# A change to a kernel

A Trainium2 kernel in raw Bass. Each change is traced through the code before it is run; then its result is given, and at the end why.

## The inputs

From the reference program:

~~~python
D_MODEL = 1024
BATCH = 1
SEQ = 1024
DEPTH = 1
D_MIX = D_MODEL
D_CONV = D_MIX // 2
CONV_GROUPS = 8
CONV_WIDTH = 31
D_HGRN = D_MIX - D_CONV
HGRN_HEADS = 4
HGRN_HEAD_DIM = D_HGRN // HGRN_HEADS
HGRN_CHUNK = 64
D_IN = 2 * D_CONV + 4 * D_HGRN
PEER_HEADS = 8
PEER_KEY_DIM = 256
PEER_N_KEYS = 128
PEER_N_EXPERTS = PEER_N_KEYS * PEER_N_KEYS
PEER_TOPK = 16
PEER_BLOCK = 128
EPS = 1e-6
kernel_name = "hybrid_conv_hgrn2_peer_block"
_drawn_inputs = setup_inputs
def setup_inputs(seed: int = 0) -> dict:
    key = jax.random.key(seed)
    ks = jax.random.split(key, 16)
    f32 = jnp.float32
    nrm = lambda k, shp, sc: jax.random.normal(k, shp, f32) * sc
    return {
        "x": jax.random.normal(ks[0], (BATCH, SEQ, D_MODEL), f32),
        "norm_mix_g": 1.0 + nrm(ks[1], (DEPTH, D_MODEL), 0.02),
        "w_in": nrm(ks[2], (DEPTH, D_MODEL, D_IN), D_MODEL ** -0.5),
        "conv_w": nrm(ks[3], (DEPTH, CONV_WIDTH, D_CONV), CONV_WIDTH ** -0.5),
        "conv_b": nrm(ks[4], (DEPTH, D_CONV), 0.02),
        "conv_norm_g": 1.0 + nrm(ks[5], (DEPTH, D_CONV), 0.02),
        "conv_norm_b": nrm(ks[6], (DEPTH, D_CONV), 0.02),
        "hgrn_lb_logits": nrm(ks[7], (DEPTH + 1, D_HGRN), 0.1),
        "hgrn_norm_g": 1.0 + nrm(ks[8], (DEPTH, D_HGRN), 0.02),
        "w_out": nrm(ks[9], (DEPTH, D_MIX, D_MODEL), D_MIX ** -0.5),
        "norm_ffn_g": 1.0 + nrm(ks[10], (DEPTH, D_MODEL), 0.02),
        "peer_w_query": nrm(ks[11], (DEPTH, D_MODEL, PEER_HEADS * PEER_KEY_DIM), D_MODEL ** -0.5),
        "peer_sub_keys": nrm(ks[12], (DEPTH, PEER_HEADS, 2, PEER_N_KEYS, PEER_KEY_DIM // 2),
                             (PEER_KEY_DIM // 2) ** -0.5),
        "peer_u": nrm(ks[13], (DEPTH, PEER_N_EXPERTS, D_MODEL), D_MODEL ** -0.5),
        "peer_v": nrm(ks[14], (DEPTH, PEER_N_EXPERTS, D_MODEL), 0.5),
        "final_norm_g": 1.0 + nrm(ks[15], (D_MODEL,), 0.02),
    }
def setup_inputs(seed=0):
    import zlib
    import numpy as np
    out = dict(_drawn_inputs(seed))
    spreads = {}
    factors = {}
    for name, (base, spread) in spreads.items():
        noise = np.random.default_rng([zlib.crc32(name.encode()), seed]).standard_normal(out[name].shape)
        drawn = base * np.exp(spread * noise) if base else spread * noise
        out[name] = __import__('jax').numpy.asarray(drawn.astype(out[name].dtype))
    for name, factor in factors.items():
        out[name] = (out[name] * factor).astype(out[name].dtype)
    return out
~~~

## The kernel

This version passes the check below. Parts that the changes do not touch are left out, as marked.

~~~python
from contextlib import ExitStack
import concourse.bass as bass
from concourse import mybir
from concourse.bass import IndirectOffsetOnAxis, ds
P = 128
T = 1024
D = 1024
TB = T // P
KC = D // P
HALF = 512
NH = T // HALF
CG = 4
# ... lines 13 to 16 left out
LEVELS = 6
# ... lines 18 to 32 left out
BASE = 1
# ... lines 34 to 57 left out
class Ring:
# ... lines 59 to 65 left out
    def high(self, act, s, turn):
        act.wait_ge(self.w_in[s], 16 * turn + 16)
        act.activation(self.wh[:, s, :], self.wf[:, s, :], ACT.Copy, scale=WS)
        act.activation(self.wf[:, s, :], self.wf[:, s, :], ACT.Copy, scale=WS).then_inc(self.w_hi, 1)
    def high_part(self, act, s, turn):
        act.wait_ge(self.w_in[s], 16 * turn + 16)
        act.activation(self.wh[:, s, :], self.wf[:, s, :], ACT.Copy, scale=WS).then_inc(self.w_hi, 1)
# ... lines 73 to 96 left out
class NormSplit:
    def __init__(self, done, turn, src, scaled, small, psum, banks, ident, gain, xh, xl):
        self.first = TB * turn
        self.src, self.scaled, self.psum, self.banks = src, scaled, psum, banks
# ... lines 101 to 107 left out
    def out(self, t, u):
        return slice(4 * u, 4 * u + 4), slice(t * P, (t + 1) * P)
    def bank(self, t, u):
        return self.psum[:, self.banks[(2 * t + u) % 4], :]
# ... lines 112 to 119 left out
    def high(self, act, t):
        for u in range(2):
            k, cols = self.out(t, u)
            act.wait_ge(self.tp_done, 2 * (self.first + t) + u + 1)
            act.activation(self.xh[:, k, cols], self.bank(t, u).rearrange("p (k n) -> p k n", k=4),
                           ACT.Copy).then_inc(self.hi_ok, 1)
# ... lines 126 to 135 left out
    def low(self, dve, t):
        for u in range(2):
            k, cols = self.out(t, u)
            dve.wait_ge(self.hi_ok, 2 * (self.first + t) + u + 1)
            dve.tensor_tensor(self.xl[:, k, cols], self.bank(t, u).rearrange("p (k n) -> p k n", k=4),
                              self.xh[:, k, cols], ALU.subtract).then_inc(self.lo_ok, 1)
    def transpose(self, pe, t):
        pe.wait_ge(self.scaled_done, self.first + t + 1)
        for u in range(2):
            if t >= 2:
                pe.wait_ge(self.lo_ok, 2 * (self.first + t - 2) + u + 1)
            for j in range(4):
                last = pe.transpose(self.bank(t, u)[:, j * P:(j + 1) * P],
# ... lines 149 to 153 left out
def hybrid_block(nc, x, const_f, const_b, const_m, const_e, params, mix_g, ffn_g, w_stream, w_v, w_out, w_q,
                 keys, u_t, u_rows, v_t, final_g, out, gates, acts, normed):
    top = ExitStack()
    with top:
        def sb(ctx, name, shape, dt):
            return ctx.enter_context(nc.sbuf_tensor(name, shape, dt))
        def sems(name):
            return top.enter_context(nc.semaphore(name))
        psum = top.enter_context(nc.psum_tensor("psum", [P, 8, HALF], F32))
# ... lines 163 to 209 left out
        with ExitStack() as inner:
            queries(nc, inner, sb, sems, psum, xh, xl, ring_q, q_mm, w_q, ring_u, u_t, keys, scores)
# ... lines 212 to 217 left out
class Head:
# ... lines 219 to 221 left out
        at = flat.shape[1] - 4 * size
        self.vh = flat[:, 0:at].bitcast(BF16).rearrange("p (s c n) -> p s c n", s=2, c=CPG)
        self.gt = flat[:, at:at + 2 * size].rearrange("p (s b c t) -> p s b c t", s=2, c=CPG, t=GT)
        self.at = flat[:, at + 2 * size:at + 4 * size].rearrange("p (s c n) -> p s c n", s=2, c=CPG)
# ... lines 226 to 242 left out
    def high_weight(self, act, c):
        act.wait_ge(self.w_ok, c + 1)
        act.activation(self.w_first[0][:, c, :], self.at[:, 0, c, :], ACT.Copy).then_inc(self.w_hi, 1)
# ... lines 246 to 255 left out
    def load_piece(self, sp, g, i):
        n = TD // GT // PIECES
        b = slice(i * n, (i + 1) * n)
# ... lines 259 to 264 left out
def mixer(nc, ctx, sb, sems, norms, psum, x, x_in, gain_in, spare, small, region_x, y, region_k, region_w, ident, group_mean, stat, const_b, const_m,
# ... lines 266 to 268 left out
    spread_rows = [slice(P // 4 * q, P // 4 * q + NSTAT) for q in range(4)]
# ... lines 270 to 274 left out
    val = region_w[:, CG:2 * CG, :].rearrange("p a (b n) -> p (a b) n", b=2)
    glu = sb(ctx, "glu", [P, CG, PAD + T], F32)
    gte = sb(ctx, "gte", [P, CG, T], F32)
    restart = sb(ctx, "restart", [P, T], BF16)
    cm = sb(ctx, "cm", [P, (LEVELS + 1) * P], I32)
    hg_flat = sb(ctx, "hg_rest", [P, 6 * CG * P], F32)
    wo_raw = hg_flat[:, 0:2 * D].rearrange("p (s n) -> p s n", s=2)
    wo_h = hg_flat[:, 2 * D:3 * D].bitcast(F16).rearrange("p (s n) -> p s n", s=2)
    wo_l = spare[:, :].bitcast(F16).rearrange("p (s n) -> p s n", s=2)
    wo_in = [sems(f"wo_in{i}") for i in range(2)]
    wo_out = [sems(f"wo_out{i}") for i in range(2)]
    wo_hi, wo_lo = sems("wo_hi"), sems("wo_lo")
    wvh, wvl = (y[:, CG + 2 * i:CG + 2 * i + 2, :].bitcast(F16).rearrange("p a (b n) -> p (a b) n", b=4)
                for i in range(2))
    norm = NormSplit(norms, 0, y, hg_flat[:, :].rearrange("p (s n) -> p s n", s=3), small, psum, (4, 5, 6, 7), ident,
                     spare[:, :], xh, xl)
    lb, omlb = lbs[:, 0:CG], lbs[:, CG:2 * CG]
    tmp = [lbs[:, (2 + i) * CG:(3 + i) * CG] for i in range(6)]
    hgrn_gain = tmp[0]
    masks_in = sems("masks_in")
    restart_in = sems("restart_in")
    proj = [sems(f"proj{b}") for b in range(4)]
    proj_out = [sems(f"proj_out{b}") for b in range(4)]
    pad_ok = sems("pad_ok")
    lb_step = sems("lb_step")
    lb_exp = sems("lb_exp")
    ln_ok = sems("ln_ok")
    key_ok = sems("key_ok")
    conv = sems("conv")
    GATES, AS, F, Q, G = (0, 2), (1, 3), (4, 6), (6, 8), (8, 10)
    STREAM = (0, 2, 1, 3)
    BEFORE_V, V_ITEMS = F[0], KC // 2
    V_FIRST = 2 * BEFORE_V
    V_TURNS = TB // 4
    AS1_FIRST = 2 * AS[1] + 1
    def item(turn, s, before_v):
        return 2 * turn + s + (0 if before_v else V_ITEMS)
    in_glu = glu[:, :, :].rearrange("p c n -> p (c n)")[:, 0:8 * CG * P].rearrange(
        "p (i h t) -> p i h t", i=8, h=CG)
    hg_rest = hg_flat[:, :].rearrange("p (i h t) -> p i h t", i=6, h=CG)
    lev = [in_glu[:, i] for i in range(LEVELS)]
    k_end, q_beg = in_glu[:, LEVELS], in_glu[:, LEVELS + 1]
    near_k, near_q = (hg_rest[:, i] for i in range(2))
    att, k_end_t = (hg_rest[:, 2 + i] for i in range(2))
    state = [hg_rest[:, 4 + i] for i in range(2)]
# ... lines 320 to 327 stand in the diff
    def gate_half(n):
        c, h = divmod(n, NH)
        return G[0] + c // 2, c % 2, c, slice(h * HALF, (h + 1) * HALF)
    def unit(buf, n):
        c, h = divmod(n, NH)
        return buf[:, c, h * HALF:(h + 1) * HALF]
    C_BANK = SCORE[1]
    c_mm, c_ok = sems("center_mm"), sems("center_ok")
    init = sems("hg_init")
    x_sub, x_exp, q_mul = sems("x_sub"), sems("x_exp"), sems("q_mul")
    sc_mm, sc_ok = sems("sc_mm"), sems("sc_ok")
    kt_mm, kt_ok = sems("kt_mm"), sems("kt_ok")
    u_mm, s_ok, o_mm, o_ok = sems("u_mm"), sems("s_ok"), sems("o_mm"), sems("o_ok")
# ... lines 341 to 348 stand in the diff
    GATE_ITEMS = {0: (1, 0), 2: (0, 1), 4: (1, 1)}
    def bank(i):
        return psum[:, i, :].rearrange("p (h t) -> p h t", h=CG)
    def blocks(l):
        hs = CHUNK >> l
        for first in range(0, P, 2 * hs if l < BY_BLOCKS else TILE):
            if l < BY_BLOCKS:
                t = slice(first + hs, first + 2 * hs)
# ... lines 357 to 363 stand in the diff
        @blk.sync
        def _(sp):
            def load(turn, s):
                ring.load(sp, s, w_stream[ds(turn * 2 + s, 1), :, :])
            ring.first_load(sp, w_stream)
            for i in range(EARLY_X, TB // 2):
                load_pair(sp, y, x, x_in, i)
            sp.dma_start(cm[:, :], const_m).then_inc(masks_in, 16)
            for turn in range(1, BEFORE_V):
                for s in range(2):
                    sp.wait_ge(w_lo, BASE + item(turn, s, True) - 1)
                    ring.load(sp, s, w_stream[2 * STREAM[turn] + s:2 * STREAM[turn] + s + 1, :, :])
            def load_v(j, seen):
                sp.wait_ge(w_lo, BASE + seen)
                sp.dma_start(wf[:, j % 2, :], w_v[j, :, :]).then_inc(w_in[j % 2], 16)
            load_v(0, AS1_FIRST)
            load_v(2, AS1_FIRST + 1)
            load_v(1, AS1_FIRST + 2)
            sp.wait_ge(w_lo, BASE + AS1_FIRST + 3)
            load(BEFORE_V, 0)
            load_v(3, AS1_FIRST + 4)
            sp.wait_ge(w_lo, BASE + AS1_FIRST + 6)
            load(BEFORE_V, 1)
            with sp.Fori(BEFORE_V + 1, Q[0] + 1) as turn:
                for s in range(2):
                    sp.wait_ge(w_lo, BASE + item(turn, s, False) - 1)
                    load(turn, s)
            def put(j):
                sp.wait_ge(wo_lo, j + 1)
                sp.dma_start(stash[j, :, 0:HALF], wo_h[:, j % 2, :].bitcast(F32)).then_inc(wo_out[j % 2], 16)
                sp.dma_start(stash[KC + j, :, 0:HALF], wo_l[:, j % 2, :].bitcast(F32)).then_inc(wo_out[j % 2], 16)
            for j in range(KC):
                if j >= 2:
                    put(j - 2)
                sp.dma_start(wo_raw[:, j % 2, :], w_out[j * P:(j + 1) * P, :]).then_inc(wo_in[j % 2], 16)
            put(KC - 2)
            put(KC - 1)
            with sp.Fori(Q[0] + 1, G[0] + 1) as turn:
                for s in range(2):
                    sp.wait_ge(w_lo, BASE + item(turn, s, False) - 1)
                    load(turn, s)
            for s in range(2):
                sp.wait_ge(w_lo, BASE + item(G[0], s, False) + 1)
                ring.load(sp, s, w_stream[2 * (G[0] + 1) + s:2 * (G[0] + 1) + s + 1, :, :])
            for i in range(2):
# ... lines 409 to 418 left out
        def _(pe):
            begin(pe, proj)
            def first_turn(s, t):
                b, cols = 2 * s + t // (TB // NH), slice(t * P, (t + 1) * P)
# ... lines 423 to 429 left out
                for k in range(KC):
                    row = slice(k * P, (k + 1) * P)
# ... lines 432 to 436 left out
            def column_item(turn, s, skip):
                for h in range(NH):
                    b = 2 * s + h
                    cols = slice(h * HALF, (h + 1) * HALF)
                    pe.wait_ge(proj_out[b], BASE + skip + turn)
                    for k in range(KC):
                        row = slice(k * P, (k + 1) * P)
# ... lines 444 to 457 left out
                first_turn(0, t - AHEAD)
                if t >= AHEAD + 2:
                    first_turn(1, t - AHEAD - 2)
                norm.transpose(pe, t)
            for t in range(TB - AHEAD, TB):
                first_turn(0, t)
            for t in range(TB - AHEAD - 2, TB):
                first_turn(1, t)
            turns(1, AS[1], True)
            pe.wait_ge(w_lo, BASE + AS1_FIRST)
            column_item(AS[1], 0, 0)
            pe.wait_ge(w_lo, BASE + AS1_FIRST + 2)
            column_item(AS[1], 1, 0)
            turns(BEFORE_V, F[1], False)
            pe.wait_ge(w_lo, BASE + V_FIRST + V_ITEMS)
            for t in range(TB):
                a, cols = psum[:, t % 4, :], slice(t * P, (t + 1) * P)
                pe.wait_ge(proj_out[t % 4], BASE + F[1] + t // 4)
                for k in range(KC):
                    pe.matmul(a, xh[:, k, cols], wvh[:, k, :], start=(k == 0), stop=False)
                    pe.matmul(a, xh[:, k, cols], wvl[:, k, :], start=False, stop=False)
                    last = pe.matmul(a, xl[:, k, cols], wvh[:, k, :], start=False, stop=(k == KC - 1))
                last.then_inc(proj[t % 4], 1)
            turns(F[1], G[0], False, V_TURNS)
            begin(pe, [sc_mm, kt_mm, u_mm, o_mm])
            pe.wait_ge(init, BASE + 1)
            pe.wait_ge(conv, BASE + CG * TAPS)
            for b in range(LAST_BANK):
                pe.wait_ge(proj_out[b], BASE + G[0] + V_TURNS)
            def gate_part(n, first, end):
                turn, s, _, cols = gate_half(n)
                if first == 0:
                    pe.wait_ge(w_lo, BASE + item(turn, s, False) + 1)
                    if n:
                        pe.wait_ge(g_out, n)
                for k in range(first, end):
                    row = slice(k * P, (k + 1) * P)
                    pe.matmul(psum[:, G_BANK, :], wh[:, s, row], xh[:, k, cols], start=(k == 0), stop=False)
                    pe.matmul(psum[:, G_BANK, :], wh[:, s, row], xl[:, k, cols], start=False, stop=False)
                    last = pe.matmul(psum[:, G_BANK, :], wl[:, s, row], xh[:, k, cols], start=False,
                                     stop=(k == KC - 1))
                if end == KC:
                    last.then_inc(g_mm, 1)
            for n in range(TB):
                v_blk = val[:, n, :].rearrange("p (h t) -> p h t", h=CG)
# ... lines 503 to 514 stand in the diff
                pe.wait_ge(kt_ok, BASE + n)
                for hh in range(CG):
                    last = pe.transpose(bank(2)[:, hh, :], k_end[:, hh, :], ident)
                last.then_inc(kt_mm, 1)
                gate_part(n, 0, G_FIRST)
                pe.wait_ge(kt_ok, BASE + n + 1)
                if n == 1:
                    pe.wait_ge(proj_out[LAST_BANK], BASE + G[0] + V_TURNS)
                if n >= 2:
                    pe.wait_ge(s_ok, BASE + n - 1)
                for hh in range(CG):
# ... lines 526 to 532 stand in the diff
                pe.wait_ge(o_ok, BASE + n)
# ... lines 534 to 539 stand in the diff
                    last = pe.matmul(bank(5)[:, hh, :], state[n % 2][:, hh, :], q_beg[:, hh, :], start=False,
                                     stop=True, skip_group_check=True)
                last.then_inc(o_mm, 1)
                gate_part(n, G_SECOND, KC)
        @blk.scalar
        def _(act):
            begin(act, [ring.w_hi, *proj_out, lb_exp, ln_ok])
            def high(turn, s, before_v):
                ring.high(act, s, turn + (0 if before_v else V_ITEMS // 2))
            def slices(turn, first, body, ahead, before_v, skip=0):
                for s in range(2):
                    for h in range(NH):
                        b = 2 * s + h
                        act.wait_ge(proj[b], BASE + skip + turn + 1)
                        if body is not None:
                            body(psum[:, b, :], turn * 2 + (s - 2 * first), h).then_inc(proj_out[b], 1)
                    if s < ahead:
                        high(turn + 1, s, before_v)
            def forget(ps, c, h):
                act.activation(logf[:, ds(c, 1), h * HALF:(h + 1) * HALF], ps, ACT.Sigmoid, scale=BACK)
                return act.activation(key[:, ds(c, 1), h * HALF:(h + 1) * HALF], ps, ACT.Sigmoid, scale=-BACK)
            def gate(ps, c, h):
                return act.activation(glu[:, ds(c, 1), PAD + h * HALF:PAD + (h + 1) * HALF], ps, ACT.Sigmoid,
                                      scale=BACK)
            def silu_to(buf):
                return lambda ps, c, h: act.activation(buf[:, ds(c, 1), h * HALF:(h + 1) * HALF], ps, ACT.Silu,
                                                       scale=BACK)
            act.wait_ge(lb_step, BASE + 3)
            act.activation(tmp[2], tmp[1], ACT.Exp)
            act.activation(tmp[3], tmp[4], ACT.Exp).then_inc(lb_exp, 1)
            act.wait_ge(lb_step, BASE + 7)
            act.activation(tmp[2], lb, ACT.Sqrt)
            for i in range(TB + 2):
                if i < TB:
                    act.wait_ge(x_in[i // 2], 16)
                    norm.square(act, i)
                if 1 <= i <= TB:
                    norm.root(act, i - 1)
                if i >= 2:
                    norm.high(act, i - 2)
                if i in (2, 3):
                    ring.high(act, i - 2, 0)
            slices(GATES[0], 0, gate, 2, True)
            slices(AS[0], 0, None, 2, True)
            def high_v(j):
                act.wait_ge(w_in[j % 2], 16 * (BEFORE_V + j // 2) + 16)
                act.activation(wvh[:, 2 * j:2 * j + 2, :], wf[:, j % 2, :].rearrange("p (a n) -> p a n", a=2),
                               ACT.Copy, scale=WS)
                act.activation(wf[:, j % 2, :], wf[:, j % 2, :], ACT.Copy, scale=WS).then_inc(w_hi, 1)
# ... lines 589 to 606 left out
            for t in range(TB):
                act.wait_ge(proj[t % 4], BASE + F[1] + t // 4 + 1)
                act.activation(val[:, t, :], psum[:, t % 4, :], ACT.Copy, scale=BACK).then_inc(proj_out[t % 4], 1)
# ... lines 610 to 612 left out
                act.activation(wo_h[:, t % 2, :], wo_raw[:, t % 2, :], ACT.Copy, scale=WS)
                act.activation(wo_raw[:, t % 2, :], wo_raw[:, t % 2, :], ACT.Copy, scale=WS).then_inc(wo_hi, 1)
            act.wait_ge(lb_step, BASE + 7)
# ... lines 616 to 622 left out
            def outputs(n):
                act.wait_ge(o_mm, BASE + n + 1)
                act.activation(y[:, 4:8, ds(n * P, P)], bank(5), ACT.Copy)
                act.activation(logf[:, :, ds(n * P, P)], bank(5), ACT.Square).then_inc(o_ok, 1)
            def centered(n):
                act.wait_ge(c_mm, n + 1)
                act.activation(unit(y, n), psum[:, C_BANK, :], ACT.Copy)
                act.activation(key[:, :, ds(n * P, P)], bank(C_BANK), ACT.Square).then_inc(c_ok, 1)
            def gates(n):
                _, _, c, cols = gate_half(n)
                act.wait_ge(g_mm, n + 1)
                act.activation(gte[:, c, cols], psum[:, G_BANK, :], ACT.Copy, scale=BACK).then_inc(g_out, 1)
            def levels(n):
                b_blk = logf[:, :, ds(n * P, P)]
                if n == 0:
                    act.wait_ge(conv, BASE + CG * TAPS + CG)
                for hh in range(CG):
                    last = act.activation(k_end[:, hh, :], b_blk[:, hh, :], ACT.Exp, scale=-1.0,
                                          bias=b_blk[:, hh, P - 1:P])
                last.then_inc(x_exp, 1)
                for l in range(LEVELS):
                    hs = CHUNK >> l
                    act.wait_ge(x_sub, BASE + n * LV + (l + 1))
                    a = seg(lev[l], 2 * hs)
                    act.activation(a[:, :, :, 0:hs], a[:, :, :, 0:hs], ACT.Exp, scale=-1.0)
                    act.activation(a[:, :, :, hs:2 * hs], a[:, :, :, hs:2 * hs], ACT.Exp).then_inc(x_exp, 1)
                    if n and l == CENTER_AT:
                        centered(n - 1)
                act.wait_ge(x_sub, BASE + n * LV + LV)
                act.activation(near_k, near_q, ACT.Exp, scale=-1.0)
                act.activation(near_q, near_q, ACT.Exp).then_inc(x_exp, 1)
            def last_query(s, h):
                turn, b = Q[0] + 1, 2 * s + h
                act.wait_ge(proj[b], BASE + V_TURNS + turn + 1)
                silu_to(qry)(psum[:, b, :], turn * 2 + (s - 2 * Q[0]), h).then_inc(proj_out[b], 1)
            def last_queries():
                for s in range(2):
                    for h in range(NH):
                        if (s, h) != LAST_QUERY:
                            last_query(s, h)
                    if s == 0:
                        high(Q[0] + 2, s, False)
                levels(0)
            def decays(n, first):
                b_blk = logf[:, :, ds(n * P, P)]
                if first:
                    last_queries()
                else:
                    levels(n)
                if not first:
                    outputs(n - 1)
                    gates(n - 1)
                act.wait_ge(o_mm, BASE + n)
                act.activation(q_beg, b_blk, ACT.Exp).then_inc(x_exp, 1)
                act.wait_ge(s_ok, BASE + n)
                act.activation(decay[:, :, 0:1], b_blk[:, :, P - 1:P], ACT.Exp).then_inc(x_exp, 1)
                for l in range(BY_BLOCKS):
# ... lines 680 to 686 stand in the diff
                if n in GATE_ITEMS:
                    slot, turn = GATE_ITEMS[n]
                    ring.high_part(act, slot, first_g + turn)
# ... lines 690 to 699 stand in the diff
                decays(n, n == 0)
            centered(TB - 1)
            outputs(TB - 1)
            gates(TB - 1)
        @blk.gpsimd
        def _(pool):
            begin(pool, [ring.w_lo, pad_ok, key_ok])
            def low(turn, s, before_v):
                ring.low(pool, s, item(turn, s, before_v))
            pool.memset(glu[:, :, 0:PAD], 0.0).then_inc(pad_ok, 1)
            pool.dma_start(restart[:, :], const_b[:, P * 8:P * 8 + T]).then_inc(restart_in, 16)
            for s in range(2):
                ring.low(pool, s, s)
            pool.wait_ge(restart_in, 16)
            pool.memset(restart[:, :].rearrange("p (b i) -> p b i", i=P)[:, :, CHUNK:CHUNK + 1],
                        1.0).then_inc(pad_ok, 1)
            def low_v(j, at):
                pool.wait_ge(w_hi, BASE + at + 1)
                pool.tensor_tensor(wvl[:, 2 * j:2 * j + 2, :], wf[:, j % 2, :].rearrange("p (a n) -> p a n", a=2),
                                   wvh[:, 2 * j:2 * j + 2, :], ALU.subtract).then_inc(w_lo, 1)
            with pool.Fori(1, AS[1]) as turn:
                for s in range(2):
                    low(turn, s, True)
            ring.low(pool, 0, AS1_FIRST - 1)
            low_v(0, AS1_FIRST)
            ring.low(pool, 1, AS1_FIRST + 1)
            low_v(2, AS1_FIRST + 2)
            low_v(1, AS1_FIRST + 3)
            ring.low(pool, 0, AS1_FIRST + 4)
            low_v(3, AS1_FIRST + 5)
            ring.low(pool, 1, AS1_FIRST + 6)
            with pool.Fori(BEFORE_V + 1, F[1] + 1) as turn:
                for s in range(2):
                    low(turn, s, False)
            for j in range(KC):
                pool.wait_ge(wo_hi, j + 1)
                pool.tensor_tensor(wo_l[:, j % 2, :], wo_raw[:, j % 2, :], wo_h[:, j % 2, :],
                                   ALU.subtract).then_inc(wo_lo, 1)
            pool.wait_ge(lb_step, BASE + 7)
            for b in range(4):
                pool.wait_ge(proj_out[b], BASE + F[1])
            for c in range(CG):
                pool.tensor_scalar(key[:, c, :], key[:, c, :], omlb[:, c:c + 1], 1.0,
                                   ALU.mult, ALU.mult).then_inc(key_ok, 1)
            with pool.Fori(F[1] + 1, G[0]) as turn:
                for s in range(2):
                    low(turn, s, False)
            for i in range(2):
                pool.wait_ge(wo_out[i], 32 * (KC // 2))
            pool.memset(att, 0.0)
            pool.memset(near_att[:, :, :], 0.0)
            pool.memset(state[0], 0.0).then_inc(init, 1)
            ring.low(pool, 0, item(G[0], 0, False))
            pool.tensor_scalar(hgrn_gain, param("hgrn_g"), XS, None, ALU.mult)
        @blk.vector
        def _(dve):
            begin(dve, [lb_step, conv])
            dve.tensor_tensor(group_mean, ident, group_mean, ALU.subtract)
            l0, l1 = param("lb0"), param("lb1")
            dve.tensor_tensor(tmp[0], l0, l1, ALU.max).then_inc(lb_step, 1)
            dve.wait_ge(lb_step, BASE + 1)
            dve.tensor_tensor(tmp[1], l0, tmp[0], ALU.subtract).then_inc(lb_step, 1)
            dve.tensor_tensor(tmp[4], l1, tmp[0], ALU.subtract).then_inc(lb_step, 1)
            dve.wait_ge(lb_exp, BASE + 1)
            dve.tensor_tensor(tmp[5], tmp[2], tmp[3], ALU.add).then_inc(lb_step, 1)
            dve.wait_ge(lb_step, BASE + 4)
            dve.reciprocal(tmp[0], tmp[5]).then_inc(lb_step, 1)
            dve.wait_ge(lb_step, BASE + 5)
            dve.tensor_tensor(lb, tmp[2], tmp[0], ALU.mult).then_inc(lb_step, 1)
            dve.tensor_tensor(omlb, tmp[3], tmp[0], ALU.mult).then_inc(lb_step, 1)
            for i in range(TB + 2):
                if i < TB:
                    norm.mean(dve, i)
                if i == 1:
                    dve.wait_ge(gain_in, 16)
                if 1 <= i <= TB:
                    norm.scale(dve, i - 1)
                if i >= 2:
                    norm.low(dve, i - 2)
            dve.wait_ge(masks_in, 16)
            near, same = (cm[:, (LEVELS - 1 + i) * P:(LEVELS + i) * P] for i in range(2))
            dve.tensor_tensor(near, near, same, ALU.bitwise_or).then_inc(lb_step, 1)
            dve.wait_ge(lb_step, BASE + 8)
            masks = cm[:, :].rearrange("p (l t) -> p l t", t=P)
            for first in range(0, P, TILE):
                tile = slice(first, first + TILE)
                last = dve.tensor_copy(near_m[tile, :, :], masks[tile, :, tile])
            last.then_inc(lb_step, 1)
            def gated(pair, s):
                turn = AS[pair]
                for h in range(NH):
                    b = 2 * s + h
                    dve.wait_ge(proj_out[b], BASE + turn)
                    dve.wait_ge(proj[b], BASE + turn + 1)
                    a = glu[:, 2 * pair + s, PAD + h * HALF:PAD + (h + 1) * HALF]
                    dve.scalar_tensor_tensor(out=a, in0=psum[:, b, :], scalar=BACK, in1=a, op0=ALU.mult,
                                             op1=ALU.mult).then_inc(proj_out[b], 1)
            cw, cbias = param("conv_w"), param("conv_b")
            def total(c):
                return psum[:, 4 + 2 * (c % 2):6 + 2 * (c % 2), :].rearrange("p a n -> p (a n)")
            def taps(pair, start, end):
                first = pair * 2 * TAPS
# ... lines 802 to 821 left out
                if pair == 0:
                    taps(0, 1, 13)
                    gated(1, 0)
                    taps(0, 13, 17)
                    gated(1, 1)
                    taps(0, 17, PAD)
                else:
                    taps(1, 1, PAD)
                for i in range(2):
                    c = 2 * pair + i
                    dve.wait_ge(conv, BASE + first + 2 * PAD + i - 1)
                    dve.scalar_tensor_tensor(out=y[:, c, :], in0=glu[:, c, PAD:PAD + T],
                                             scalar=cw[:, c * TAPS + PAD:c * TAPS + PAD + 1], in1=total(c),
                                             op0=ALU.mult, op1=ALU.add).then_inc(conv, 1)
            dve.wait_ge(pad_ok, BASE + 2)
            for c in range(CG):
                dve.wait_ge(ln_ok, BASE + c + 1)
                dve.tensor_tensor_scan(logf[:, c, :], restart[:, :], logf[:, c, :], 0.0, ALU.mult,
                                       ALU.add).then_inc(conv, 1)
            begin(dve, [init, x_sub, q_mul, sc_ok, s_ok])
            def exponents(n):
                b_blk = logf[:, :, ds(n * P, P)]
                if n:
                    dve.wait_ge(sc_mm, BASE + n * LV)
                for l in range(LV):
                    hs = CHUNK >> l
                    bs = seg(b_blk, 2 * hs)
                    ref = bs[:, :, :, hs - 1:hs].to_broadcast([P, CG, P // (2 * hs), 2 * hs])
                    to = lev[l] if l < LEVELS else near_q
                    dve.tensor_tensor(seg(to, 2 * hs), bs, ref, ALU.subtract).then_inc(x_sub, 1)
            def intra(n):
                q_blk = qry[:, :, ds(n * P, P)]
                k_blk = key[:, :, ds(n * P, P)]
                for l in range(LEVELS):
                    hs = CHUNK >> l
                    dve.wait_ge(x_exp, BASE + n * (LV + 3) + (l + 2))
                    a = seg(lev[l], 2 * hs)[:, :, :, 0:hs]
                    dve.tensor_tensor(a, a, seg(k_blk, 2 * hs)[:, :, :, 0:hs], ALU.mult)
                    a = seg(lev[l], 2 * hs)[:, :, :, hs:2 * hs]
                    dve.tensor_tensor(a, a, seg(q_blk, 2 * hs)[:, :, :, hs:2 * hs], ALU.mult).then_inc(q_mul, 1)
                dve.wait_ge(x_exp, BASE + n * (LV + 3) + (LV + 1))
                dve.scalar_tensor_tensor(out=near_k, in0=near_k, scalar=HUGE, in1=k_blk, op0=ALU.min, op1=ALU.mult)
                dve.scalar_tensor_tensor(out=near_q, in0=near_q, scalar=TINY, in1=q_blk, op0=ALU.max,
                                         op1=ALU.mult).then_inc(q_mul, 1)
                dve.tensor_tensor(k_end, k_end, k_blk, ALU.mult).then_inc(q_mul, 1)
# ... lines 867 to 878 stand in the diff
                dve.wait_ge(u_mm, BASE + n + 1)
                dve.wait_ge(s_ok, BASE + n)
                dve.wait_ge(x_exp, BASE + n * (LV + 3) + (LV + 3))
                dve.wait_ge(o_mm, BASE + n)
                for hh in range(CG):
                    last = dve.scalar_tensor_tensor(out=state[(n + 1) % 2][:, hh, :], in0=state[n % 2][:, hh, :],
                                                    scalar=decay[:, hh, 0:1], in1=bank(4 - n % 2)[:, hh, :],
                                                    op0=ALU.mult, op1=ALU.add)
                last.then_inc(s_ok, 1)
            dve.wait_ge(conv, BASE + CG * TAPS + CG)
            for i in range(2):
                dve.wait_ge(wo_out[i], 32 * (KC // 2))
            exponents(0)
            dve.wait_ge(init, BASE + 1)
            dve.wait_ge(lb_step, BASE + 9)
            dve.wait_ge(key_ok, BASE + CG)
            for b in range(LAST_BANK):
                dve.wait_ge(proj_out[b], BASE + G[0] + V_TURNS)
            intra(0)
            exponents(1)
            states(0)
            dve.wait_ge(proj_out[LAST_BANK], BASE + G[0] + V_TURNS)
            for n in range(1, TB - 1):
                intra(n)
                exponents(n + 1)
                states(n)
            intra(TB - 1)
    return glu, gte, hg_flat, spare, hgrn_gain, wo_in
def project_out(nc, ctx, sb, sems, norms, psum, region_x, y, region_k, region_w, shared, param, spread_w, stash, ident, stat,
                x, x_in, gain_in, const_in, ffn_g, small, normed, ring, q_mm, w_q):
    glu, gte, hg_flat, spare, hgrn_gain, wo_in = shared
    h_acc = region_x
    xh, xl = halves(y)
    yh, yl = halves(region_k)
    oh, ol = halves(region_w)
    sq_hgrn, sq_conv = region_k[:, 0:CG, :], region_k[:, CG:2 * CG, :]
    scaled = hg_flat[:, :].rearrange("p (s n) -> p s n", s=3)
    gain = spare[:, :]
    QUARTERS = HALF // P
    QUARTER = P // QUARTERS
    TILES = [slice(QUARTER * q, QUARTER * (q + 1)) for q in range(QUARTERS)]
    ROWS = [slice(QUARTER * q, QUARTER * q + NSTAT) for q in range(QUARTERS)]
    spread = spread_w[:, :].rearrange("p (c n) -> p c n", n=P)
    rstd = glu[:, 1, 0:NH * P].rearrange("p (h t) -> p h t", h=NH)
    (stat_mm, root_ok, rstd_ok, spread_mm, scaled_ok, gated_ok, gate_ok, silu_ok, hi_ok, low_dve, low_pool, o_mm,
# ... lines 924 to 944 left out
    with nc.Block() as blk:
# ... lines 946 to 960 left out
        def _(pe):
# ... lines 962 to 979 left out
            def first_query(start, end):
# ... lines 981 to 986 left out
                for k in range(start, end):
                    row = slice(k * P, (k + 1) * P)
# ... lines 989 to 998 left out
            for t in range(TB):
                half = t // (TB // NH)
                rows = slice(t * P, (t + 1) * P)
# ... lines 1002 to 1004 left out
                for h in range(2):
                    i = 2 * t + h
                    cols = slice(h * HALF, (h + 1) * HALF)
# ... lines 1008 to 1032 left out
        def _(act):
            g, b = param("conv_g"), param("conv_nb")
            def high(i):
# ... lines 1036 to 1041 left out
                act.activation(at(yh, (c, h)), at(y, (c, h)), ACT.Copy,
# ... lines 1043 to 1136 left out
def queries(nc, ctx, sb, sems, psum, xh, xl, ring, q_mm, w_q, next_ring, u_t, keys, scores):
# ... lines 1138 to 1151 left out
    with nc.Block() as blk:
        @blk.sync
        def _(sp):
            sp.dma_start(kt[:, :, :], keys).then_inc(k_in, 16)
# ... lines 1156 to 1162 left out
        def _(pe):
            begin(pe, [s_mm], FOUR)
            def body(pair):
                for s in range(2):
                    pe.wait_ge(w_lo, FOUR + 2 * pair + s + 1)
                    for h in range(NH):
# ... lines 1169 to 1171 left out
                        cols = slice(h * HALF, (h + 1) * HALF)
                        pe.wait_ge(q_ok, FOUR + 4 * pair + (b - 3))
                        for k in range(KC):
                            row = slice(k * P, (k + 1) * P)
# ... lines 1176 to 1180 left out
                for s in range(2):
                    for h in range(NH):
# ... lines 1183 to 1188 left out
                        for j in range(4):
                            tokens = slice(h * HALF + j * P, h * HALF + (j + 1) * P)
# ... lines 1191 to 1199 left out
        def _(act):
            begin(act, [q_hi], FOUR)
            def body(pair, next_high):
                for s in range(2):
                    for h in range(NH):
# ... lines 1205 to 1207 left out
                        act.activation(qh[:, s, h * HALF:(h + 1) * HALF], psum[:, q_bank(pair, b), :], ACT.Copy,
                                       scale=1.0 / WS).then_inc(q_hi, 1)
                        if isinstance(pair, int) and pair == 0 and b == 0:
                            act.wait_ge(k_in, 16)
                            act.activation(kh[:, :, :], kt[:, :, :], ACT.Copy, scale=WS).then_inc(k_hi, 1)
# ... lines 1213 to 1224 left out
        def _(dve):
            begin(dve, [q_ok, s_ok], FOUR)
            def low(pair, s, h):
                b = 2 * s + h
                cols = slice(h * HALF, (h + 1) * HALF)
# ... lines 1230 to 1254 left out
def select_and_activate(nc, ctx, sb, sems, psum, scores, ident, iota16, const_b, xh, xl, ring, u_t, gates, acts, rows,
# ... lines 1256 to 1314 left out
    at = 4 * D
    row = ([work[:, r * D:(r + 1) * D] for r in range(2 * SLOT_ROWS)]
           + [flat[:, r * D:(r + 1) * D] for r in range(MANY * SLOT_ROWS)])
# ... lines 1318 to 1372 left out
    with nc.Block() as blk:
# ... lines 1374 to 1405 left out
        def _(pe):
            def unit(s, par, h):
                after(pe, a_ge, 2 * s + (h - 3))
                cols = slice(GATHERED * P + h * DHALF, GATHERED * P + (h + 1) * DHALF)
                a = psum[:, 2 * par + h, 0:DHALF]
                for n in range(KC):
                    row = slice(n * P, (n + 1) * P)
# ... lines 1413 to 1454 left out
        def _(act):
# ... lines 1456 to 1461 left out
            def pick(s, par, n, j, slot=None):
                if n is not None and j == 0:
                    after(act, step, STEPS * n - STEPS + CAND_DONE)
                    act.activation(sc[:, :, :], scores[:, ds(n, 1), :, :].rearrange("p a h n -> p (a h) n"),
                                   ACT.Copy).then_inc(sc_in, 1)
# ... lines 1467 to 1479 left out
            def keep_selection(n):
# ... lines 1481 to 1483 left out
                act.activation(picks[:, :, ds(n * P - P, P)],
                               psum[:, 7, 0:2 * P].rearrange("p (a t) -> p a t", a=2), ACT.Copy).then_inc(tp_ok, 1)
                act.activation(gate[:, ds(n * P - P, P)], psum[:, 7, 2 * P:3 * P], ACT.Copy).then_inc(tp_ok, 1)
            def spread(s, par, n, j):
                half = half_spread(n, j)
                for h in range(2):
# ... lines 1490 to 1495 left out
                    for b in range(2):
                        at = OCT * (o % 4) + 4 * b
                        act.activation(tile[:, u, :, at:at + 4].rearrange("p c t -> p t c"),
                                       psum[:, 4 + 2 * r + b, :].rearrange("p (t c) -> p t c", t=4),
                                       ACT.Copy).then_inc(g_ok, 1)
# ... lines 1501 to 1562 left out
        def _(dve):
# ... lines 1564 to 1584 left out
            def search(n, groups):
# ... lines 1586 to 1614 left out
                for first, end, width, at in ((0, WIDE, TOPK, 0), (WIDE, TOPK, NARROW, WIDE * TOPK)):
                    shape = [P, HEADS, end - first, width]
                    last = dve.tensor_tensor(
                        cand[:, :, at:at + (end - first) * width].rearrange("p h (a b) -> p h a b", b=width),
                        a[:, :, first:end, :].to_broadcast(shape), two[:, :, 1:2, 0:width].to_broadcast(shape), ALU.add)
# ... lines 1620 to 1633 left out
                then(dve.tensor_tensor(ex[:, :, :], tops[:, :, :],
                                       tops[:, :, 0:1].to_broadcast([P, HEADS, TOPK]), ALU.subtract))
# ... lines 1636 to 1642 left out
                for a in range(TOPK):
                    last = dve.scalar_tensor_tensor(
                        out=hit[:, :, :, a], in0=rank[:, :, :, :].rearrange("p h i k -> p (h i) k"), scalar=float(a),
                        in1=bidf[:, :, a:a + 1].to_broadcast([P, HP, TOPK]), op0=ALU.is_equal, op1=ALU.mult)
# ... lines 1647 to 1655 left out
                then(dve.tensor_tensor(sel[:, 2, :].rearrange("p (h k) -> p h k", h=HEADS), ex[:, :, :],
                                       es[:, 1, :].rearrange("p (h a) -> p h a", a=1).to_broadcast(
# ... lines 1658 to 1661 left out
            def octet(n, o):
                r = o % 2
                def per_token(ap):
                    return ap.rearrange("p (q a t) -> p q a t", q=ROWS, a=1).to_broadcast([P, ROWS, P, LANES])
                iota = iota_2[:, :, :, :].to_broadcast([P, ROWS, P, LANES])
# ... lines 1667 to 1720 left out
def combine(nc, ctx, sb, sems, psum, h_acc, region_y, buffers, u_rows, v_t, normed, rows, row_gate, dot,
# ... lines 1722 to 1726 left out
    vh, gt, at = head.vh, head.gt, head.at
# ... lines 1728 to 1746 left out
    row = ([region_y[:, j, :] for j in range(TB)] + [more_rows[:, j, :] for j in range(BOTH - 2 - TB)]
           + [buffers[i][:, :, :].bitcast(F32).rearrange("p a n -> p (a n)") for i in (1, 2)])
# ... lines 1749 to 1779 left out
    def where(o):
        return slice((o // 2) * P, (o // 2 + 1) * P), slice((o % 2) * HALF, (o % 2 + 1) * HALF)
# ... lines 1782 to 1797 left out
    with nc.Block() as blk:
# ... lines 1799 to 1864 left out
        def _(act):
            def body(g, par, half, of_u):
                after(act, y_mm, O * g - O)
                for what, c in split_order(g):
# ... lines 1869 to 1873 left out
                    if what == "v":
                        act.wait_ge(v_in[c], 16 * g + 16)
                        act.activation(vh[:, par, c, :], vf[c], ACT.Copy).then_inc(v_hi, 1)
                    else:
# ... lines 1878 to 1881 left out
                        act.activation(wh[par][:, c, :], at[:, par, c, :], ACT.Copy).then_inc(w_hi, 1)
# ... lines 1883 to 2058 left out
def _layout(i):
# ... lines 2060 to 2091 left out
    return {
# ... lines 2093 to 2104 left out
        "keys": c(np.asarray(i["peer_sub_keys"])[0].reshape(HP, NK, P).transpose(2, 0, 1)),
# ... lines 2106 to 2125 left out
~~~

## The check

Each version is built for the chip and then run in the instruction-level simulator with its race detector on. The run must end, and the outputs must be finite and agree with the reference within bounds. A version can fail by a data race, a semaphore race, a deadlock, NaN or inf, wrong values, a read of memory that it has not written, or a refusal by the build. The simulator fills memory that was never written with NaN and refuses most reads of bytes that still belong to an earlier tile.

## Change 1, to the kernel above

~~~diff
--- before.py
+++ after.py
@@ -320,8 +320,8 @@
     decay = sb(ctx, "hg_decay", [P, CG, 2], F32)
     LV = LEVELS + 1
     TINY, HUGE = 1e-34, 1e34
-    SCORE = (0, 1, 6)
-    NS = len(SCORE)
+    SCORE = (0, 1, 6, 0, 0, 1, 1)
+    COPIED = (0, 0, 0, 1, 1, 2, 2)
     G_BANK = 7
     G_FIRST, G_SECOND = 3, 5
     g_mm, g_out = sems("gate_mm"), sems("gate_out")
@@ -341,8 +341,9 @@
     BY_BLOCKS = 3
     CENTER_AT = 2
     TILE = 32
-    LC = LV + 1
-    near_att = sb(ctx, "hg_near", [P, CG, TILE], F32)
+    PAIRED = (LV - BY_BLOCKS) // 2
+    LC = BY_BLOCKS + PAIRED + 1
+    near_att = sb(ctx, "hg_near", [P, CG, 2 * TILE], F32)
     near_m = sb(ctx, "hg_near_m", [P, LEVELS + 1, TILE], I32)
     LAST_QUERY = (1, 1)
     LAST_BANK = 3
@@ -357,7 +358,8 @@
                 yield slice(first, first + hs), t, t if l < 2 else slice(hs, 2 * hs)
             else:
                 tile = slice(first, first + TILE)
-                yield tile, tile, slice(0, TILE)
+                layer = (l - BY_BLOCKS) % 2
+                yield tile, tile, slice(layer * TILE, layer * TILE + TILE)
     def seg(ap, n):
         return ap.rearrange("p h (s i) -> p h s i", i=n)
     with nc.Block() as blk:
@@ -503,12 +505,12 @@
                 for l in range(LV):
                     keys, queries = (lev[l], lev[l]) if l < LEVELS else (near_k, near_q)
                     pe.wait_ge(q_mul, BASE + n * (LV + 2) + (l + 1))
-                    pe.wait_ge(sc_ok, BASE + n * LC + max(l + 1 - NS, 0))
-                    if n and SCORE[l % NS] == C_BANK:
+                    pe.wait_ge(sc_ok, BASE + n * LC + COPIED[l])
+                    if n and SCORE[l] == C_BANK:
                         pe.wait_ge(c_ok, n)
                     for hh in range(CG):
                         for s, t, to in blocks(l):
-                            last = pe.matmul(bank(SCORE[l % NS])[s, hh, to], keys[:, hh, s], queries[:, hh, t],
+                            last = pe.matmul(bank(SCORE[l])[s, hh, to], keys[:, hh, s], queries[:, hh, t],
                                              start=True, stop=True)
                     last.then_inc(sc_mm, 1)
                 pe.wait_ge(q_mul, BASE + n * (LV + 2) + (LV + 1))
@@ -526,7 +528,7 @@
                     last = pe.matmul(bank(4 - n % 2)[:, hh, :], k_end_t[:, hh, :], v_blk[:, hh, :],
                                      start=True, stop=True)
                 last.then_inc(u_mm, 1)
-                pe.wait_ge(sc_ok, BASE + n * LC + LV)
+                pe.wait_ge(sc_ok, BASE + n * LC + (LC - 1))
                 pe.matmul(psum[:, C_BANK, :], group_mean, unit(y, n), start=True, stop=True).then_inc(c_mm, 1)
                 gate_part(n, G_FIRST, G_SECOND)
                 pe.wait_ge(sc_ok, BASE + n * LC + LC)
@@ -534,6 +536,11 @@
                 for hh in range(CG):
                     pe.matmul(bank(5)[:, hh, :], v_blk[:, hh, :], att[:, hh, :], start=(hh == 0), stop=False,
                               skip_group_check=True)
+                for hh in range(CG):
+                    for first in range(0, P, TILE):
+                        tile = slice(first, first + TILE)
+                        pe.matmul(bank(5)[:, hh, tile], v_blk[tile, hh, :], near_att[tile, hh, TILE:2 * TILE],
+                                  start=False, stop=False, skip_group_check=True)
                 pe.wait_ge(q_mul, BASE + n * (LV + 2) + (LV + 2))
                 pe.wait_ge(s_ok, BASE + n)
                 for hh in range(CG):
@@ -680,7 +687,7 @@
                     act.wait_ge(sc_mm, BASE + n * LV + (l + 1))
                     for s, t, to in blocks(l):
                         out = att if l < 2 else near_att
-                        last = act.activation(out[s, :, to], bank(SCORE[l % NS])[s, :, to], ACT.Copy)
+                        last = act.activation(out[s, :, to], bank(SCORE[l])[s, :, to], ACT.Copy)
                     last.then_inc(sc_ok, 1)
                 if n == 0:
                     last_query(*LAST_QUERY)
@@ -690,10 +697,10 @@
                 act.wait_ge(kt_mm, BASE + n + 1)
                 act.wait_ge(u_mm, BASE + n)
                 act.activation(k_end_t, bank(2), ACT.Copy).then_inc(kt_ok, 1)
-                act.wait_ge(sc_ok, BASE + n * LC + LV)
+                act.wait_ge(sc_ok, BASE + n * LC + (LC - 1))
                 for first in range(0, P, TILE):
                     tile = slice(first, first + TILE)
-                    last = act.activation(att[tile, :, tile], near_att[tile, :, :], ACT.Copy)
+                    last = act.activation(att[tile, :, tile], near_att[tile, :, 0:TILE], ACT.Copy)
                 last.then_inc(sc_ok, 1)
             first_g = (V_ITEMS + 2 * G[0]) // 2
             for n in range(TB):
@@ -867,12 +874,14 @@
                 if n - 1 in GATE_ITEMS:
                     slot, turn = GATE_ITEMS[n - 1]
                     ring.low_part(dve, slot, item(G[0] + turn, slot, False))
-                for l in range(BY_BLOCKS, LV):
-                    dve.wait_ge(sc_mm, BASE + n * LV + (l + 1))
-                    dve.wait_ge(sc_ok, BASE + n * LC + l)
+                for pair in range(PAIRED):
+                    l = BY_BLOCKS + 2 * pair
+                    dve.wait_ge(sc_mm, BASE + n * LV + (l + 2))
+                    dve.wait_ge(sc_ok, BASE + n * LC + (BY_BLOCKS + pair))
                     dve.memset(decay[:, 0:1, 1:2], 0.0)
-                    mask = near_m[:, l - 1:l, :].to_broadcast([P, CG, TILE])
-                    dve.copy_predicated(near_att[:, :, :], mask, bank(SCORE[l % NS])[:, :, 0:TILE]).then_inc(sc_ok, 1)
+                    mask = near_m[:, l - 1:l + 1, :].rearrange("p (a l) t -> p a (l t)", a=1).to_broadcast(
+                        [P, CG, 2 * TILE])
+                    dve.copy_predicated(near_att[:, :, :], mask, bank(SCORE[l])[:, :, 0:2 * TILE]).then_inc(sc_ok, 1)
                 dve.wait_ge(x_exp, BASE + n * (LV + 3) + (LV + 2))
                 dve.tensor_tensor(q_beg, q_beg, q_blk, ALU.mult).then_inc(q_mul, 1)
             def states(n):
~~~

### Trace

1. Hunks in order.
- `SCORE` becomes a seven-entry table (0, 1, 6, 0, 0, 1, 1). `COPIED` is new and `NS` goes.
- `PAIRED` = (7 - 3)//2 = 2, `LC` goes from 8 to 6, and `near_att` goes from [128, 4, 32] to [128, 4, 64] F32.
- `blocks` sends odd levels from 3 up to columns 0:32 and even ones to 32:64.
- PE score loop: banks from `SCORE[l]`, `sc_ok` wait by `COPIED[l]`.
- PE center matmul waits for `LC - 1`.
- Sixteen new matmuls into bank 5 read `near_att[..., 32:64]`.
- ACT copies use `SCORE[l]`; the last ACT copy reads layer 0 only.
- DVE predicated copies go from four to two, each 64 columns wide, with a two-level mask.

2. Count of `sc_ok` per block n. ACT gives one each for l = 0, 1, 2, reaching 6n+3. DVE pair 0 waits for 6n+3 and gives 6n+4; pair 1 waits for 6n+4 and gives 6n+5. ACT waits for `n * LC + (LC - 1)` = 6n+5 and gives 6n+6. For n = 0 the values end at 6, for n = 3 they run 18 to 24, and for n = 7 they end at 48. Each value has one possible producer because ACT's own increments come in order from one engine, and DVE's two pairs and ACT's last copy each wait for the one before. No semaphore race appears, and the total equals `LC`.

3. Does PE overwrite a score bank too early? Levels 0, 1 and 2 go to banks 0, 1 and 6 after `sc_ok` 6n, when the score copies of block n-1 are finished. Levels 3 and 4 go to bank 0 after 6n+1, which is ACT's copy of level 0. Levels 5 and 6 go to bank 1 after 6n+2, ACT's copy of level 1. DVE pair 0 reads bank 0 after `sc_mm` 7n+5, the end of level 4, and PE's remaining levels use bank 1. Pair 1 waits for 7n+7. At n+1, level 0 returns to bank 0 only after 6n+6. ACT's read of bank 6 meets neither. Banks are separated.

4. Bank 1 is also `C_BANK`. The center matmul of block n waits for 6n+5, so pair 1 has finished reading it. `centered(n)` reads bank 1 and gives `c_ok`; level 1 of n+1 waits for `c_ok` n+1, and levels 5 and 6 repeat that wait harmlessly. `pe.wait_ge(c_ok, n)` closes this one.

5. Could the new waits form a cycle? Level 3 and 4 need only ACT's level 0 copy, and 5 and 6 only its level 1 copy; neither needs DVE's copies. DVE pair 0 needs PE to finish level 4, and pair 1 level 6. ACT's last copy needs pair 1. PE's `kt_ok` n+1 wait needs ACT's `k_end_t` copy, which precedes ACT's wait for 6n+5. The center matmul follows and needs only DVE. The next `centered(n)` on ACT comes in `levels(n + 1)`, whose `x_sub` comes from `exponents(n + 1)`, and that waits only for `sc_mm` 7(n+1). At n = 0 `centered` is skipped, and at n = 7 it is called after the loop. There is no cycle.

6. Does `start=True` at level 4 destroy level 3 in the same bank and quadrant? The Trainium skill (PSUM) states that the flag clears written-bits over bank and quadrants, leaving data alone. Each score matmul is whole (`start=True, stop=True`), so nothing accumulates afterwards on level 3's columns. Data in 0:32 survives while 32:64 is written.

7. The mask. `near_m[:, l - 1:l + 1, :]` is [128, 2, 32], contiguous with steps 32 and 1, so the merge gives [128, 1, 64], broadcast to [128, 4, 64]. For l = 3 it holds masks 2 and 3; for l = 5 masks 4 and 5. The old index was `l - 1` as well, so level 6 takes index 5, the one OR-ed with `same`. Output and PSUM data are both [128, 4, 64]. All 128 partitions of columns 0:64 were written by the two levels: four 32-row tiles times two 32-column layers. The single tensor input from PSUM is legal, and SBUF operands start at partition 0.

8. Values of the layers. Layer 0 holds levels 2, 3 and 5, layer 1 levels 4 and 6. Are zeros guaranteed elsewhere? `pool.memset(near_att[:, :, :], 0.0)` covers the widened tensor, and each block rewrites the same masked positions. ACT's level 2 copy goes to columns 16:32 only, as `to` for l = 2 is slice(16, 32). ACT's final copy puts layer 0 into the diagonal tiles of `att`, zero at layer 1's positions. Nothing is counted twice or kept from an older block.

9. The new product. `v_blk[tile, hh, :]` is 32 by 128 and `near_att[tile, hh, 32:64]` is 32 by 32, so the result is 128 by 32, put at query columns `tile` of head hh. Keys on partitions, queries on columns: this is the diagonal tile's contribution. The `att` matmuls use `start=(hh == 0)`; the first clears bank 5's bits and the rest set theirs, so all 512 columns have the bit set and the new matmuls add. The `state` matmuls then add too and close the group.

10. Ordering on `near_att[..., 32:64]`. Before the read: PE waits for `n * LC + LC`, which ACT gives after waiting for both DVE pairs. After the read: DVE's pair 0 of n+1 waits for `sc_mm` 7(n+1)+5, a matmul that PE issues after the sixteen. The Trainium skill (TensorE) states that matmuls complete in program order, so the reads are finished. ACT's level 2 write at n+1 touches only layer 0, which PE does not read directly.

11. Do the row tiles collide? The sixteen matmuls use row positions 0, 32, 64, 96 back to back and all write bank 5 on all quadrants, at disjoint columns. The Trainium skill (PSUM) warns that different row tiles must not write one bank at the same time and that the chip raises an error for it. No wait stands between them, so this is a real hazard on silicon. Whether the check raises it is another matter: they lie in one engine's queue, and their columns within the four are disjoint. The passing code slices `ROWS` at 32q and `rstd` as four 128-token quarters, which suggests similar row-position operands, but the matmuls that use them are left out. This stays the main open risk.

12. Remaining places. Row starts 0/32/64/96 are among the positions named by the TensorE page. The DVE rewrite of `near_att` by pair 1 after pair 0 waits for pair 0's own increment, `BY_BLOCKS + pair`. Growth is 512 bytes per partition, small. Old uses of `NS` and `SCORE[l % NS]` on the printed lines are all replaced.

13. Weighing. Counts, banks, masks, layers and sums close. The riskiest new access is PE's read of `near_att[tile, hh, TILE:2 * TILE]`, closed before by `pe.wait_ge(sc_ok, BASE + n * LC + LC)` and after by DVE's `sc_mm` wait. The row-tile writes into bank 5 are the one way left to a reported conflict. The forecast is a pass, with a bank conflict as the alternative.

Verdict before the run: it passes the check (chance of passing: 70 in 100).

### Result

The version failed with a data race.

~~~text
PsumBankConflict: PSUM bank conflict (core 0): PE WRITE(psum) and the earlier PE WRITE(psum) both use PSUM bank 5, partitions 0-31, and nothing orders them: the earlier instruction is PE instruction #1433 and engine PE is only synchronized with PE instructions through #1408. PSUM collision: two Tensor Engine matmuls from different row tiles (stationary operands at SBUF partitions 0 and 32, tiling mode 32x128) write the same PSUM bank quadrant (partitions 0-127 and 0-127) without ordering. The PE array runs different row tiles of one tiling mode concurrently; on trn2 this is NRT error 1004 (PSUM_COLLISION) at 4 or more fp32 columns per matmul and silently wrong sums at 1-2 columns.
Prior Instruction I-1513 :  PE Matmult out=[dt.float32@psum_set+2560:[[4096, 128], [1, 32]]] in=[dt.float32@hg_near_set+32:[[256, 32], [1, 32]], dt.float32@region_w_set+4096:[[8192, 32], [1, 128]]] start_tensor_calc=False stop_tensor_calc=False tile_size=(32, 128) tile_position=(0, 0) 
Current Instruction I-1514 :  PE Matmult out=[dt.float32@psum_set+2592:[[4096, 128], [1, 32]]] in=[dt.float32@hg_near_set+8224:[[256, 32], [1, 32]], dt.float32@region_w_set+266240:[[8192, 32], [1, 128]]] start_tensor_calc=False stop_tensor_calc=False tile_size=(32, 128) tile_position=(32, 0) 
~~~

## Trying a fix

Step 11 found this fault: I-1513 and I-1514 are the new matmuls of `hh` = 0 at row tiles 0 and 32, both writing bank 5. A repair can complete each row tile before the next; a PE semaphore does so and keeps the separate layer-1 product.

~~~diff
--- before.py
+++ after.py
@@ -345,4 +345,5 @@
     LC = BY_BLOCKS + PAIRED + 1
     near_att = sb(ctx, "hg_near", [P, CG, 2 * TILE], F32)
+    near_mm = sems("near_mm")
     near_m = sb(ctx, "hg_near_m", [P, LEVELS + 1, TILE], I32)
     LAST_QUERY = (1, 1)
@@ -537,9 +538,12 @@
                     pe.matmul(bank(5)[:, hh, :], v_blk[:, hh, :], att[:, hh, :], start=(hh == 0), stop=False,
                               skip_group_check=True)
-                for hh in range(CG):
-                    for first in range(0, P, TILE):
-                        tile = slice(first, first + TILE)
-                        pe.matmul(bank(5)[:, hh, tile], v_blk[tile, hh, :], near_att[tile, hh, TILE:2 * TILE],
-                                  start=False, stop=False, skip_group_check=True)
+                for i in range(P // TILE):
+                    tile = slice(i * TILE, (i + 1) * TILE)
+                    if i:
+                        pe.wait_ge(near_mm, n * (P // TILE) + i)
+                    for hh in range(CG):
+                        last = pe.matmul(bank(5)[:, hh, tile], v_blk[tile, hh, :], near_att[tile, hh, TILE:2 * TILE],
+                                         start=False, stop=False, skip_group_check=True)
+                    last.then_inc(near_mm, 1)
                 pe.wait_ge(q_mul, BASE + n * (LV + 2) + (LV + 2))
                 pe.wait_ge(s_ok, BASE + n)
~~~

Four matmuls now share each row tile, and the next tile waits for the fourth one's completion at 4n+1, 4n+2 or 4n+3. Between blocks, `o_mm` and `o_ok` order bank 5. The waits need only earlier PE work, so they form no cycle. The new risks are the semaphore total and the change from 32-row tiles to the full-row `state` matmuls, which the message's rule about one tiling mode does not forbid. A pass is likely. Chance of passing: 82 in 100.

The patched version passed the check.

The patched version passed the check but was not run on a chip. The patch cures the fault: each later row tile waits for the fourth matmul of the one before, and the next block's first tile follows the `o_ok` wait. It keeps the paired copies and the separate product, and gives up only the overlap of the four row tiles. The printed lines show no other place to mend.

## Why change 1 failed

The Trainium skill (PSUM) has the deciding rule: different row tiles may not write one bank and quadrant at once, and software must order them. Before the change, the only matmuls of this loop over `n` that wrote bank 5 were those on `att` and `state`, which use all 128 rows, so no two row tiles met there. A chip would be harmed: at 32 columns that page gives error 1004 (chip not run).

The trace in hindsight. Step 11 found the exact place and rule, and step 13 then forecast a pass. The error is in step 11's weighing: "they lie in one engine's queue, and their columns within the four are disjoint". Neither point protects. The Trainium skill (TensorE) has matmuls in different row groups running concurrently, about 4 ns apart, although they come from one queue. The PSUM page places the limit on bank and quadrant, whatever the columns.

Step 11 also leaned on the `ROWS` and `rstd` slices of another block, and it misread the second: with `NH` = 2, `rstd` is two parts of 128 columns, not four quarters. Those lines print no matmul and so show nothing about two row tiles in one bank.

The printed loop was enough: `for first in range(0, P, TILE)` changes the stationary partition while `bank(5)` stays, with no wait inside. The check fails a version by a data race, and it reports two unordered writes of this kind as one. The deciding steps 2, 9 and 10 hold: the patched version keeps their semaphore counts, their sums and their order on `near_att`.

To carry over. When a change splits a matmul's contraction into row tiles of fewer than 128 partitions, check whether different row tiles write the same PSUM bank and quadrant with nothing that completes one before the next starts. Program order on the Tensor Engine and disjoint columns do not order such writes when the row tiles are of one tiling mode.
